# A change to a kernel

A Trainium2 kernel in raw Bass. Each change is traced through the code before it is run; then its result is given, and at the end why.

## The inputs

From the reference program:

~~~python
D_MODEL = 2048
BATCH = 1
SEQ = 256
DEPTH = 2
N_A_LAYERS = DEPTH // 2
N_B_LAYERS = DEPTH - N_A_LAYERS
S5_WIDTH = D_MODEL
S5_GROUP = 16
S5_GROUPS = S5_WIDTH // S5_GROUP
S5_STATE = 64
DT_MIN = 1e-3
DT_MAX = 1e-1
FOX_HEAD_DIM = 128
FOX_HEADS = D_MODEL // FOX_HEAD_DIM
FOX_WIDTH = FOX_HEADS * FOX_HEAD_DIM
Q_BLOCK = 128
RMS_EPS = 1e-6
NEG_INF = -1e30
F32 = jnp.float32
CHUNK = 64
EPS = 1e-6
NEG_INF_2 = -1e30
ROPE_BASE = 10000.0
RET_HEADS = 8
RET_DK = 128
RET_DV = 256
RET_QK_W = RET_HEADS * RET_DK
RET_V_W = RET_HEADS * RET_DV
MLA_HEADS = 16
MLA_Q_RANK = 512
MLA_KV_RANK = 512
MLA_NOPE = 128
MLA_ROPE = 64
MLA_DV = 128
MLA_V_W = MLA_HEADS * MLA_DV
N_BRANCH = 2
IN_SPLITS = (RET_QK_W, RET_QK_W, RET_V_W, RET_V_W, MLA_Q_RANK, MLA_KV_RANK, MLA_ROPE, MLA_V_W, N_BRANCH * D_MODEL)
D_IN = 2 * RET_QK_W + 2 * RET_V_W + MLA_Q_RANK + MLA_KV_RANK + MLA_ROPE + MLA_V_W + N_BRANCH * D_MODEL
_drawn_inputs = setup_inputs
def setup_inputs(seed=0):
    out = dict(first_inputs(seed))
    for name, value in second_inputs(seed + 1).items():
        if name != "x":
            out[name + "_2"] = value
    return out
def setup_inputs(seed=0):
    import zlib
    import numpy as np
    out = dict(_drawn_inputs(seed))
    spreads = {}
    factors = {'s5_a_re': 8.0,
     's5_b_glu': 8.0,
     'kv_norm': 3.648,
     'b_mod_2': 8.0,
     'g_norm_2': 8.0,
     'g_cq_2': 8.0,
     'g_ckv_2': 8.0,
     'w_uq_2': 5.787,
     'g_final_2': 2.82}
    for name, (base, spread) in spreads.items():
        noise = np.random.default_rng([zlib.crc32(name.encode()), seed]).standard_normal(out[name].shape)
        drawn = base * np.exp(spread * noise) if base else spread * noise
        out[name] = __import__('jax').numpy.asarray(drawn.astype(out[name].dtype))
    for name, factor in factors.items():
        out[name] = (out[name] * factor).astype(out[name].dtype)
    return out
~~~

## The kernel

This version passes the check below. Parts that the changes do not touch are left out, as marked.

~~~python
from contextlib import ExitStack
import math
import numpy as np
import concourse.bass as bass
from concourse import mybir
F32 = mybir.dt.float32
F32R = mybir.dt.float32r
I32 = mybir.dt.int32
ALU = mybir.AluOpType
ACT = mybir.ActivationFunctionType
AXX = mybir.AxisListType.X
P = 128
T = 256
D = 2048
KT = D // P
# ... lines 16 to 22 left out
FOX_H, MLA_H, RET_H = 16, 16, 8
FOX_SCALE = 128 ** -0.5
MLA_SCALE = (128 + 64) ** -0.5
HG = 4
MLA_G = MLA_H // HG
# ... lines 28 to 30 left out
MOD_STEPS = KT
MOD_CHUNKS = 3 * D // MODW
FIRST_JOBS = [("u", 16), ("z", 16), ("glu", 16), ("s5out", 16), ("k", 16), ("v", 16), ("f", 1),
# ... lines 34 to 40 stand in the diff
        for name, nb in names:
            per = 1
            if name[:2] == "uq":
# ... lines 44 to 46 left out
            tiles = nb if per == 1 else sum(per)
            jobs[(layer, name)] = (b, t, nb, per)
            b, t = b + nb, t + tiles
# ... lines 50 to 57 stand in the diff
for _l in range(2):
    VEC_AT[f"b_mod{_l}"] = KT * len(VECS) + 48 * _l
    VEC_AT[f"g_cq{_l}"] = KT * len(VECS) + 96 + 8 * _l
    VEC_AT[f"g_ckv{_l}"] = KT * len(VECS) + 96 + 8 * _l + 4
NVEC = KT * len(VECS) + 112
# ... lines 63 to 66 left out
    float((np.float32(2 * math.pi - TWO_PI_1).view(np.uint32) & np.uint32(0xFFFFF000)).view(np.float32))
TWO_PI_3 = float(np.float32(2 * math.pi - TWO_PI_1 - TWO_PI_2))
NORMS = [("pre0", 1, D), ("post0", KT, D), ("mid", 4, D), ("post1", KT, D), ("pre_l0", 4, D), ("cq0", 1, 512), ("ckv0", 1, 512),
# ... lines 70 to 76 stand in the diff
        out[name] = n
        n += k
    return out
NORM_NO = {n: i for i, (n, _, _) in enumerate(NORMS)}
SQ_BEFORE = running([(n, k) for n, k, _ in NORMS])
# ... lines 82 to 88 stand in the diff
def hybrid_program(nc, x_t, x_p, wstream, modstream, vecs, s5_adt, s5_b, s5_c, s5_cbd, s5_skip, fox_bf, positions,
                   eye, rope_inv, rope_swap, masks, decay, out):
    K = 1024
    BASE, TOP = 16512, 229344
    with ExitStack() as ctx:
        used = [BASE]
        def at(name, shape, dt, off):
            assert off + 4 * int(np.prod(shape[1:])) <= TOP, (name, off)
            return nc.alloc_sbuf_tensor_at(name, shape, dt, offset=off)
# ... lines 98 to 102 left out
        o_h, o_mod, o_stg, o_macc = take(16 * K), take(8 * K), take(8 * K), take(4 * K)
# ... lines 104 to 106 left out
        o_cr = take(16 * K)
        h = at("h", [P, KT, T], F32, o_h)
        xs = at("xs", [P, KT, 2, T], F32R, o_xs)
# ... lines 110 to 114 left out
        w1, w2, w3 = (at(f"w{i + 1}", [P, KT, T], F32, o_w[i]) for i in range(3))
# ... lines 116 to 149 left out
        vtmp = [at(f"vtmp{i}", [P, PAIRS, GC], F32, o) for i, o in
                enumerate((o_w[2] + 4 * K, o_w[2] + 8 * K, o_w[2] + 12 * K, o_w[1] + 12 * K))]
        shift = at("shift", [P, NCH], F32, o_krope)
        ycs = [at(f"ycs{g}", [P, 4, CH, 4, 2, GC], F32, o) for g, o in
               enumerate((o_xs + 24 * K, o_xs + 16 * K, o_xs + 24 * K, o_macc))]
        mask = at("mask", [P, 2, 384], F32, o_cr + 12 * K)
        dmat = at("dmat", [P, RET_H, 384], F32, o_cr)
        fcum = at("fcum", [P, 5, T], F32, o_cr)
        smx = at("smx", [P, 2, 384], F32, o_stg)
        ptx = at("ptx", [P, 2, 384], F32, o_stg + 3 * K)
        vtx = at("vtx", [P, 2, T], F32, o_stg + 6 * K)
        rvt = at("rvt", [P, 2, 2, T], F32, o_stg + 3 * K)
        cqr = at("cqr", [P, 4, T], F32, o_cr)
        ckr = at("ckr", [P, 4, T], F32, o_cr + 4 * K)
# ... lines 164 to 169 stand in the diff
        posi = at("posi", [P, T], I32, o_stg + 7 * K)
        acc = [ctx.enter_context(nc.psum_tensor(f"acc{i}", [P, 512], F32)) for i in range(2)]
        bank = [ctx.enter_context(nc.psum_tensor(f"bank{i}", [P, 512], F32)) for i in range(6)]
        ybank = [[bank[0], bank[1]], [bank[2], bank[3]]]
        away = {n: nc.dram_tensor(n, (P, KT, T), F32, kind="Internal").ap() for n in ("gated_retention", "ga_gate", "residual")}
        sems = {}
        def sem(name):
            if name not in sems:
                sems[name] = ctx.enter_context(nc.semaphore(name))
            return sems[name]
        raw_loaded = [sem(f"raw_loaded{i}") for i in range(RAW)]
        mod_loaded = [sem(f"mod_loaded{i}") for i in range(2)]
        (w_hi_done, w_lo_done, acc_done, acc_low_copied, acc_summed, mod_acc, mod_reduced, mod_added,
         x_staged, x_hi_done, x_lo_done, sq_done, sq_used, ms_ready, ms_rooted, rstd_ready, params_loaded,
# ... lines 184 to 194 left out
        def tile(buf, i):
            if isinstance(i, int):
                return buf[:, i, :]
            return buf[:, bass.ds(i, 1), :].rearrange("p a t -> p (a t)")
        def group(buf):
            return lambda g: buf[:, 4 * g:4 * g + 4, :]
# ... lines 201 to 215 left out
        def blocks_of(eng, key, block, side=None, fresh=False):
# ... lines 217 to 234 left out
        def tiles_of(key, j, s):
            b0, t0, nb, per = JOBS[key]
            if per == 1:
                return [(j + t0, s + t0, j, 0)]
            before = sum(per[:s])
# ... lines 240 to 250 stand in the diff
            b0, _, nb, _ = JOBS[key]
            return not isinstance(j, int) or b0 + j + SPL < NBLOCKS
        def pieces(key, j):
            b0, _, nb, per = JOBS[key]
            if per == 1:
                return None, True
            first, last = key[1][:2] == "uq" and j == 0, key[1][:3] == "ukv" and j == nb - 1
            return (None if first else (b0 + j - 1 + SPL, per[j])), last
# ... lines 259 to 309 left out
        def _(pool):
            pool.memset(part[:, :], 1.0 / 256).then_inc(sem("ones_set"), 1)
            pool.memset(ones_1[:, :], 1.0).then_inc(sem("ones_set"), 1)
            pool.wait_ge(x_lo_done, SPLIT_BEFORE["pre0"] + 4)
# ... lines 314 to 337 left out
        def _(act):
            link = linked(act, "act_step")
            def split_hi(n, s):
                slot = s % RAW
                act.wait_ge(raw_loaded[slot], n * 4 + (16 - 4 * slot))
                act.activation(whi[s % SPL][:, :], raw[slot][:, :], ACT.Copy).then_inc(w_hi_done, 1)
# ... lines 344 to 349 left out
            def project(key, side=None, held=False):
                b0 = JOBS[key][0]
                def one(j, s):
                    piece, whole = pieces(key, j)
                    for t, par, _, q in tiles_of(key, j, s):
                        if piece:
                            hi_piece(*piece, q)
                        act.wait_ge(acc_done, t + 1)
                        if key == (None, "z"):
                            z_copy(j, t)
                            continue
                        if positive(j, t - 1):
                            act.wait_ge(acc_summed, t - 1)
                        act.activation(acctmp[:, par % 2, :], acc[par % 2][:, T:2 * T], ACT.Copy).then_inc(acc_low_copied, 1)
                    if whole and split_ahead(key, j) and not (held and j == JOBS[key][2] - 1):
                        split_hi(j + (b0 + SPL), b0 + s + SPL)
                blocks_of(act, key, one, side)
            def z_copy(j, t):
# ... lines 368 to 371 left out
                act.activation(tile(w2, j), acc[t % 2][:, 0:T], ACT.Copy).then_inc(acc_summed, 1)
            def split_held(key):
                n = JOBS[key][0] + JOBS[key][2] - 1 + SPL
                split_hi(n, n)
# ... lines 376 to 390 left out
            def split_x(name, src, dst, tiles, groups=None, key=None):
                if tiles:
                    act.wait_ge(acc_done, tiles)
                for g in groups or range(SPLIT_GROUPS[name]):
                    if key:
                        act.wait_ge(sem("x_released"), released(key, g))
                    if name in STAGED_BEFORE:
                        act.wait_ge(x_staged, STAGED_BEFORE[name] + g + 1)
                    act.activation(dst[:, 4 * g:4 * g + 4, 0, :], src(g), ACT.Copy).then_inc(x_hi_done, 1)
# ... lines 400 to 403 left out
            def attend_slot(a0, k, heads):
                if k + 1 < heads:
                    i, a = k + 1, a0 + k + 1
                    act.wait_ge(sem("att_max"), a + 1)
                    for n, (lo, hi) in enumerate(((0, 128), (128, 384))):
                        last = act.activation(smx[:, i % 2, lo:hi], smx[:, i % 2, lo:hi], ACT.Exp,
                                              bias=stat[:, i % 2, 2 + n:3 + n], accum_out=stat[:, i % 2, 4 + n:5 + n])
                    last.then_inc(sem("att_exp"), 1)
                if 0 <= k - 1 < heads:
                    i, a = k - 1, a0 + k - 1
                    act.wait_ge(sem("att_turned"), a + 1)
                    if a >= 2:
                        act.wait_ge(sem("att_out"), a - 1)
                    act.activation(ptx[:, i % 2, :], bank[2][:, 0:384], ACT.Copy)
                    act.activation(vtx[:, i % 2, :], bank[3][:, 0:256], ACT.Copy).then_inc(sem("att_copied"), 1)
# ... lines 419 to 430 left out
            for k in range(KT):
                last = act.activation(h[:, k, :], h[:, k, :], ACT.Copy, scale=vcol("norm_pre0")(k))
                if k % 4 == 3:
                    last.then_inc(sem("x_scaled"), 1)
# ... lines 435 to 452 left out
            def take_b(g, i):
# ... lines 454 to 456 left out
                for m in range(2):
                    last = act.activation(bt[:, d, r, :, 64 * m:64 * m + 64], src[:, :, 64 * m:64 * m + 64], ACT.Copy,
                                          scale=half_mask(m))
                last.then_inc(sem("bt_ready"), 1)
            def take_k(g):
                act.wait_ge(sem("k_done"), 4 * (g + 1))
                src = bank[2][:, :].rearrange("p (d k c) -> p d k c", d=CH, k=4)
                for m in range(2):
                    c = slice(GC * m, GC * m + GC)
                    last = act.activation(kc[:, g, :, :, c], src[:, :, :, c], ACT.Copy, scale=half_mask(m))
                last.then_inc(sem("k_copied"), 1)
            def spread_k(g):
# ... lines 469 to 473 left out
                for j in range(4):
                    rows = slice(32 * j, 32 * j + 32)
                    last = act.activation(k128[rows, :, :, rows], kc[rows, g, :, :, :], ACT.Copy)
# ... lines 477 to 492 left out
            def z_side(j):
# ... lines 494 to 501 left out
                if j == 8:
                    act.activation(cact[:, :], vec[:, VEC_AT["c"]:VEC_AT["c"] + KT], ACT.Sigmoid).then_inc(sem("c_sigmoid"), 1)
# ... lines 504 to 508 left out
            def take_yc(g):
# ... lines 510 to 512 left out
                for m in range(2):
                    last = act.activation(ycs[g][:, 0:2, :, :, m, :].rearrange("p t s j c -> p (t s j) c"),
                                          ybank[g % 2][0][:, :].rearrange("p (n c) -> p n c", c=GC), ACT.Copy, scale=row_mask(m))
                last.then_inc(sem("yc_first"), 1)
# ... lines 517 to 519 left out
            def gelu_hi(g):
                act.wait_ge(sem("gelu_done"), g + 1)
                act.activation(xs[:, 4 * g:4 * g + 4, 0, :], group(w1)(g), ACT.Copy).then_inc(x_hi_done, 1)
            act.wait_ge(acc_done, 32)
# ... lines 524 to 537 left out
            def glu_gate(g, tiles=range(4)):
                act.wait_ge(acc_summed, JOBS[(None, "glu")][1] + 4 * g + tiles[-1] + 1)
# ... lines 540 to 545 left out
            def glu_side(j):
                if j < 4:
                    if j >= 2:
                        act.wait_ge(sem("z_used"), j - 1)
                    act.activation(stg_half(j), group(w2)(j), ACT.Sigmoid).then_inc(sem("z_gate"), 1)
# ... lines 551 to 559 left out
            project((None, "s5out"), side=square_tile("post0", w3, acc_summed, JOBS[(None, "s5out")][1]))
            root("post0")
            for g in range(4):
                if g >= 2:
                    act.wait_ge(sq_used, SQ_BEFORE["mid"] + g - 1)
                act.wait_ge(sem("residual"), g + 1)
# ... lines 566 to 569 left out
            act.wait_ge(x_lo_done, SPLIT_BEFORE["kv"] + 4)
# ... lines 571 to 582 left out
            def forget(j):
                if j == 0:
                    act.wait_ge(sem("forget_in"), 1)
                    link(act.activation(fcum[0:FOX_H, 1, :], fcum[0:FOX_H, 0, :], ACT.Abs))
                    act.activation(fcum[0:FOX_H, 1, :], fcum[0:FOX_H, 1, :], ACT.Exp, scale=-1.0).then_inc(sem("forget_exp"), 1)
                if j == 1:
                    act.wait_ge(sem("forget_1p"), 1)
                    act.activation(fcum[0:FOX_H, 1, :], fcum[0:FOX_H, 1, :], ACT.Ln).then_inc(sem("forget_ln"), 1)
            project((None, "q"), side=forget)
            act.wait_ge(acc_summed, JOBS[(None, "foxz")][1])
            for g in range(4):
                act.activation(group(w3)(g), group(w3)(g), ACT.Copy, scale=FOX_SCALE).then_inc(sem("q_scaled"), 1)
            attend_slot(0, -1, FOX_H)
            def z_gate(g):
                act.wait_ge(acc_summed, JOBS[(None, "foxz")][1] + 4 * g + 4)
                if g:
                    act.wait_ge(sem("silu_used"), g)
                act.activation(zsig[:, :, :], group(w1)(g), ACT.Sigmoid).then_inc(sem("silu_gate"), 1)
# ... lines 601 to 607 left out
            act.wait_ge(acc_done, JOBS[(None, "foxout")][1])
            for g in range(4):
                act.wait_ge(sem("silu_used"), g + 1)
                act.activation(xs[:, 4 * g:4 * g + 4, 0, :], group(w3)(g), ACT.Copy).then_inc(x_hi_done, 1)
            project((None, "foxout"), side=square_tile("post1", w1, acc_summed, JOBS[(None, "foxout")][1]))
            root("post1")
            for l in range(2):
                silu0, gates0 = 4 + 8 * l, 8 * l
                if l == 0:
                    for g in range(4):
                        if g >= 2:
                            act.wait_ge(sq_used, SQ_BEFORE["pre_l0"] + g - 1)
                        act.wait_ge(sem("residual"), 4 + g + 1)
# ... lines 621 to 626 left out
                act.dma_start(away["residual"], h[:, :, :]).then_inc(sem("residual_away"), 16)
# ... lines 628 to 638 left out
                def norm_side(j):
                    g = j // 4
                    if j % 4 == 0:
                        act.wait_ge(sem("gn_centred"), 4 * l + g + 1)
                        act.activation(stg_half(0), group(w2)(g), ACT.Square).then_inc(sem("gn_squared"), 1)
# ... lines 644 to 646 left out
                    if j % 4 == 2:
                        act.activation(group(w3)(g), group(w3)(g), ACT.Sigmoid).then_inc(sem("ga_gate"), 1)
                    if j == 15:
                        act.wait_ge(sem("ga_gate"), 4 * l + 4)
                        act.dma_start(away["ga_gate"], w3[:, :, :]).then_inc(sem("ga_away"), 16)
                act.wait_ge(acc_summed, JOBS[(l, "rg")][1])
                project((l, "rg"), side=norm_side)
                def silu_side(j):
                    if j == 0:
                        act.wait_ge(acc_summed, JOBS[(l, "cq")][1])
# ... lines 657 to 659 left out
                    act.activation(stg_half(j), group(w1)(j), ACT.Sigmoid).then_inc(sem("silu_gate"), 1)
                project((l, "cq"), side=silu_side)
                def cq_side(j):
                    if j == 0:
                        act.wait_ge(sem("silu_used"), silu0 + 4)
                        act.dma_start(away["gated_retention"], w2[:, :, :]).then_inc(sem("gated_away"), 16)
# ... lines 666 to 673 left out
                def mg_side(j):
                    if j == 0:
                        squares(f"ckv{l}", lambda g: ckr[:, :, :], lambda g: stg_half(0))
                    if j == 1:
                        root(f"ckv{l}")
                        split_x(f"ckv{l}", lambda g: ckr[:, :, :], cks, 0)
                    if j % 4 == 3:
# ... lines 681 to 683 left out
                        act.wait_ge(acc_summed, JOBS[(l, "mg")][1] + 4 * g + 4)
                        act.activation(stg_half(g), group(w2)(g), ACT.Sigmoid).then_inc(sem("silu_gate"), 1)
                project((l, "mg"), side=mg_side)
                a0 = FOX_H + MLA_H * l
# ... lines 688 to 721 stand in the diff
            root("final")
        @block.vector
        def _(dve):
# ... lines 725 to 747 left out
            def last_mod_step(key):
                if key in MOD_JOBS:
                    mod_step(MOD_JOBS.index(key), MOD_STEPS - 1, MOD_STEPS - 1)
            def project(key, dest, rows=P, side=None, turn=lambda ap: ap, held=False):
                b0, _, nb, _ = JOBS[key]
                mod = MOD_JOBS.index(key) if key in MOD_JOBS else None
                if mod is not None:
                    if mod:
                        dve.wait_ge(mod_reduced, 4 * mod)
                    dve.memset(modacc[:, :], 0.0).then_inc(mod_acc, 1)
                def one(j, s):
                    if mod is not None and not (held and j == nb - 1):
                        mod_step(mod, j, s)
                    piece, whole = pieces(key, j)
                    for t, par, jt, q in tiles_of(key, j, s):
                        if piece:
                            lo_piece(*piece, q)
                        if key == (None, "z"):
                            dve.wait_ge(acc_done, t + 1)
                            continue
                        dve.wait_ge(acc_low_copied, t + (1 if key == (None, "u") else 1 - 16))
                        dve.tensor_tensor(out=dest(jt), in0=turn(acc[par % 2][0:rows, 0:T]), in1=turn(acctmp[0:rows, par % 2, :]),
                                          op=ALU.add).then_inc(acc_summed, 1)
                    if whole and split_ahead(key, j) and not (held and j == JOBS[key][2] - 1):
                        split_lo(j + (b0 + SPL), b0 + s + SPL)
                blocks_of(dve, key, one, side or (None if key != (None, "s5out") else (lambda j: None)))
                if mod is not None:
                    dve.wait_ge(mod_reduced, 4 * (mod + 1))
                    l, c = divmod(mod, MOD_CHUNKS)
                    b = VEC_AT[f"b_mod{l}"] + 8 * c
                    dve.tensor_tensor(out=modv[l][:, 8 * c:8 * c + 8], in0=bank[5][:, 0:8], in1=vec[:, b:b + 8],
                                      op=ALU.add).then_inc(mod_added, 1)
                    dve.wait_ge(mod_added, mod + 1)
            def split_held(key):
                n = JOBS[key][0] + JOBS[key][2] - 1 + SPL
                split_lo(n, n)
# ... lines 784 to 790 left out
            def split_x(name, src, dst, g):
                dve.wait_ge(x_hi_done, SPLIT_BEFORE[name] + g + 1)
                dve.tensor_tensor(out=dst[:, 4 * g:4 * g + 4, 1, :], in0=src(g), in1=dst[:, 4 * g:4 * g + 4, 0, :].bitcast(F32),
                                  op=ALU.subtract).then_inc(x_lo_done, 1)
            normed = [0]
            def norm_split(name, src, scale, shift=None, staged=stg_half, dst=xs, first=0, stage_only=False, upto=None):
                n, g0 = SPLIT_GROUPS[name], SPLIT_BEFORE[name]
                for g in range(2 if stage_only else upto or n + 1):
                    if first <= g < n:
                        if g >= 2:
                            dve.wait_ge(x_lo_done, g0 + g - 1)
# ... lines 802 to 814 left out
            def add_normed(src, scale, total):
                for g in range(5):
# ... lines 817 to 819 left out
                    if g:
                        dve.wait_ge(sem("post_scaled"), KT * total + 4 * g)
                        dve.tensor_tensor(out=group(h)(g - 1), in0=group(h)(g - 1), in1=group(src)(g - 1), op=ALU.add
                                          ).then_inc(sem("residual"), 1)
                dve.wait_ge(sem("residual"), 4 * total + 4)
# ... lines 825 to 834 left out
            def tt(out_, a, b, op):
                return dve.tensor_tensor(out=out_, in0=a, in1=b, op=op)
# ... lines 837 to 842 left out
            def attend_slot(a0, k, heads, scale, kind, finish):
                if k + 1 < heads:
                    i, a = k + 1, a0 + k + 1
                    dve.wait_ge(sem("att_scores"), a + 1)
                    if a >= 2:
                        dve.wait_ge(sem("att_turned"), a - 1)
                    link(dve.scalar_tensor_tensor(out=smx[:, i % 2, :], in0=bank[i % 2][:, 0:384], scalar=scale,
                                                  in1=mask[:, kind, :], op0=ALU.mult, op1=ALU.add))
                    dve.reduce_max(stat[:, i % 2, 0:1], smx[:, i % 2, 0:128], AXX)
                    link(dve.reduce_max(stat[:, i % 2, 1:2], smx[:, i % 2, 128:384], AXX))
                    dve.tensor_scalar(stat[:, i % 2, 2:4], stat[:, i % 2, 0:2], -1.0, None, ALU.mult).then_inc(sem("att_max"), 1)
                if 0 <= k < heads:
                    i, a = k, a0 + k
                    dve.wait_ge(sem("att_exp"), a + 1)
                    link(dve.reciprocal(stat[:, i % 2, 6:8], stat[:, i % 2, 4:6]))
                    dve.tensor_scalar(smx[:, i % 2, 0:128], smx[:, i % 2, 0:128], stat[:, i % 2, 6:7], None, ALU.mult)
                    dve.tensor_scalar(smx[:, i % 2, 128:384], smx[:, i % 2, 128:384], stat[:, i % 2, 7:8], None, ALU.mult
                                      ).then_inc(sem("att_probs"), 1)
                if 0 <= k - 2 < heads:
                    i, a = k - 2, a0 + k - 2
                    dve.wait_ge(sem("att_out"), a + 1)
                    finish(i, bank[4 + i % 2][:, 0:T]).then_inc(sem("att_stored"), 1)
# ... lines 865 to 901 left out
            for g in range(5):
                if g < 4:
                    dve.wait_ge(sem("x_scaled"), g + 1)
                    if g >= 2:
                        dve.wait_ge(x_lo_done, SPLIT_BEFORE["pre0"] + g - 1)
# ... lines 907 to 1018 left out
            def take_yc(g):
# ... lines 1020 to 1022 left out
                for m in range(2):
                    last = dve.tensor_scalar(ycs[g][:, 2:4, :, :, m, :].rearrange("p t s j c -> p (t s j) c"),
# ... lines 1025 to 1045 left out
            def glu_mul(g):
                dve.wait_ge(sem("glu_gate"), g + 1)
                tt(group(w1)(g), group(w1)(g), group(w3)(g), ALU.mult).then_inc(x_staged, 1)
# ... lines 1049 to 1064 left out
            project((None, "glu"), lambda j: tile(w3, j), side=before_last(glu_side, gated_early), held=True)
# ... lines 1066 to 1069 left out
            project((None, "s5out"), lambda j: tile(w3, j).rearrange("p (c s) -> p s c", s=CH),
                    turn=lambda ap: ap.rearrange("p (s c) -> p s c", s=CH))
# ... lines 1072 to 1094 left out
            def forget(j):
                if j == 0:
                    dve.tensor_scalar(F[0], krope[0:FOX_H, :], bfv[:, :], None, ALU.add).then_inc(sem("forget_in"), 1)
# ... lines 1098 to 1113 left out
            def fox_slot(k):
                attend_slot(0, k, FOX_H, 1.0, 0, lambda i, o: dve.tensor_copy(w3[:, i, :], o))
            def z_mul(g):
                dve.wait_ge(sem("att_stored"), 4 * g + 4)
# ... lines 1118 to 1123 left out
            project((None, "foxz"), lambda j: tile(w1, j), side=fox_side)
# ... lines 1125 to 1133 left out
            for l in range(2):
# ... lines 1135 to 1148 left out
                project((l, "rv"), lambda j: tile(w2, j), side=rope_side)
# ... lines 1150 to 1167 left out
                project((l, "ga"), lambda j: tile(w3, j), side=ret_side)
                pair = lambda ap: ap.rearrange("p (a b) t -> p a b t", a=2)
                vst = stg[:, 1, 0:2, :]
                def norm_side(j):
                    g = j // 4
                    n = 4 * l + g + 1
                    if j % 4 == 0:
                        dve.wait_ge(sem("gn_mean"), n)
                        mean = bank[0][:, :].rearrange("p (a b t) -> p a b t", a=2, b=1).to_broadcast([P, 2, 2, T])
                        tt(pair(group(w2)(g)), pair(group(w2)(g)), mean, ALU.subtract).then_inc(sem("gn_centred"), 1)
# ... lines 1178 to 1181 left out
                    if j % 4 == 2:
# ... lines 1183 to 1185 left out
                        tt(pair(group(w2)(g)), pair(group(w2)(g)), vb, ALU.mult).then_inc(sem("gn_normed"), 1)
                project((l, "rg"), lambda j: tile(w1, j), side=norm_side)
                dve.wait_ge(sem("gn_normed"), 4 * l + 4)
                project((l, "cq"), lambda j: tile(cqr, j),
                        side=lambda j: silu_mul(silu0, j, group(w1)(j), stg_half(j), group(w2)(j)))
# ... lines 1191 to 1193 left out
                project((l, "ckv"), lambda j: tile(ckr, j), side=lambda j: latent("cq", cqr, cqs) if j == 2 else None)
                project((l, "kr"), lambda j: krope[:, :])
                def mg_side(j):
# ... lines 1197 to 1201 left out
                    if j % 4 == 3:
                        g = j // 4
                        dve.wait_ge(sem("silu_gate"), silu0 + 4 + g + 1)
                        tt(group(w2)(g), group(w2)(g), stg_half(g), ALU.mult).then_inc(sem("silu_used"), 1)
                dve.wait_ge(sem("gated_away"), 16 * (l + 1))
                project((l, "mg"), lambda j: tile(w2, j), side=mg_side)
                dve.wait_ge(sem("silu_used"), silu0 + 8)
                a0 = FOX_H + MLA_H * l
                def mla_slot(k):
                    attend_slot(a0, k, MLA_H, MLA_SCALE, 1, lambda i, o: tt(w2[:, i, :], w2[:, i, :], o, ALU.mult))
                for g in range(MLA_G):
# ... lines 1213 to 1215 left out
                        dve.wait_ge(rope_done, u)
                        rope(u, bank[5][:, j * T:(j + 1) * T], head_tile(g, 4 + j).rearrange("p (a t) -> p a t", a=1),
                             rstd[:, :].rearrange("p (a t) -> p a t", a=1), 1, 1)
# ... lines 1219 to 1249 stand in the diff
                        if j % 2:
                            ins.then_inc(x_staged, 1)
                        else:
                            ins.then_inc(sem("merged_half"), 1)
                def merged_lo(g):
                    dve.wait_ge(sem("merged_half"), 4 * l + g + 1)
# ... lines 1256 to 1267 stand in the diff
                    dve.scalar_tensor_tensor(out=h[:, j, :], in0=w2[:, j, :], scalar=mv[:, 2 * KT + j:2 * KT + j + 1],
                                             in1=h[:, j, :], op0=ALU.mult, op1=ALU.add).then_inc(sem("h_updated"), 1)
                project((l, "out"), lambda j: tile(w2, j), side=residual_side)
                dve.wait_ge(sem("h_updated"), KT * (l + 1))
            rms("final")
            for i in range(KT):
                last = dve.scalar_tensor_tensor(out=w1[:, i, :], in0=h[:, i, :], scalar=vcol("g_final")(i), in1=rstd[:, :],
                                                op0=ALU.mult, op1=ALU.mult)
            last.then_inc(sem("result_ready"), 1)
        @block.tensor
        def _(pe):
            def project(key, x_split, fresh=None, cols=P, kts=KT, side=None, before_mod=None):
                b0 = JOBS[key][0]
                def one(j, s):
                    pe.wait_ge(w_lo_done, j + (b0 + 1))
                    w = (b0 + s) % SPL
                    for t, par, _, q in tiles_of(key, j, s):
                        if positive(j, t - 1):
                            pe.wait_ge(acc_summed, t - 1)
                        for k in range(kts):
                            if fresh and isinstance(j, int) and j == 0 and q == 0 and k % 4 == 0:
                                pe.wait_ge(x_lo_done, SPLIT_BEFORE[fresh] + k // 4 + 1)
# ... lines 1290 to 1303 left out
                        mm.then_inc(acc_done, 1)
                blocks_of(pe, key, one, side, fresh)
                if key in MOD_JOBS:
                    mod = MOD_JOBS.index(key)
                    pe.wait_ge(mod_acc, (MOD_STEPS + 1) * (mod + 1))
                    if before_mod:
                        pe.wait_ge(*before_mod)
# ... lines 1311 to 1333 left out
            def attend_slot(a0, k, heads, scores, value):
                if k + 1 < heads:
                    i, a = k + 1, a0 + k + 1
                    if a >= 2:
                        pe.wait_ge(sem("att_max"), a - 1)
                    scores(i, bank[i % 2]).then_inc(sem("att_scores"), 1)
                if 0 <= k - 1 < heads:
                    i, a = k - 1, a0 + k - 1
                    if a:
                        pe.wait_ge(sem("att_copied"), a)
                    for m in range(2):
                        pe.transpose(bank[3][:, m * P:(m + 1) * P], value(i)[:, m * P:(m + 1) * P], ident[:, :])
                    pe.wait_ge(sem("att_probs"), a + 1)
                    for m in range(3):
                        mm = pe.transpose(bank[2][:, m * P:(m + 1) * P], smx[:, i % 2, m * P:(m + 1) * P], ident[:, :])
                    mm.then_inc(sem("att_turned"), 1)
                if 0 <= k - 2 < heads:
                    i, a = k - 2, a0 + k - 2
                    pe.wait_ge(sem("att_copied"), a + 1)
                    if a >= 2:
                        pe.wait_ge(sem("att_stored"), a - 1)
                    o = bank[4 + i % 2]
                    pe.matmul(o[:, 0:T], vtx[:, i % 2, 0:P], ptx[:, i % 2, 0:T], start=True, stop=False, skip_group_check=True)
                    pe.matmul(o[:, P:T], vtx[:, i % 2, P:T], ptx[:, i % 2, T:384], start=False, stop=True,
                              skip_group_check=True).then_inc(sem("att_out"), 1)
# ... lines 1359 to 1397 left out
            def ends(g):
                pe.wait_ge(acc_summed, 4 * g + 4)
# ... lines 1400 to 1478 left out
            unrolled = lambda j: None
# ... lines 1480 to 1484 left out
            project((None, "k"), xs, fresh="kv")
            project((None, "v"), xs)
            project((None, "f"), xs, cols=FOX_H)
            project((None, "q"), xs, fresh="pre1")
            pe.wait_ge(sem("q_scaled"), 4)
            pe.wait_ge(sem("cum_ready"), 1)
            def fox_scores(i, b):
                sel = ident[:, i:i + 1]
                for n, (lo, m) in enumerate(((0, P), (P, T))):
                    o = b[:, lo:lo + m]
                    pe.matmul(o, w3[:, i, n * P:(n + 1) * P], w1[:, i, 0:m], start=True, stop=False)
# ... lines 1496 to 1507 stand in the diff
            for l in range(2):
                if l == 0:
                    pe.wait_ge(ms_ready, NORM_NO["pre_l0"])
                    rms("pre_l0", stg_half)
                project((l, "rq"), xs, fresh=f"pre_l{l}")
                project((l, "rk"), xs)
                def rope_side(j):
                    if j % 2:
                        u = j // 2
                        if u == 0:
                            pe.wait_ge(acc_summed, JOBS[(l, "rv")][1])
# ... lines 1519 to 1547 left out
                                       start=False, stop=True, skip_group_check=True)
                    mm.then_inc(sem("ret_out"), 1)
                def ret_side(j):
# ... lines 1551 to 1557 stand in the diff
                            ret_result(j // 2 - 1)
                    if j == 15:
                        ret_result(RET_H - 1)
                project((l, "ga"), xs, side=ret_side, before_mod=(sem("ret_stored"), RET_H * (l + 1)))
                def norm_side(j):
                    g = j // 4
                    if j % 4 == 0:
                        pe.wait_ge(sem("ret_stored"), RET_H * (l + 1))
                        src, b, done = group(w2)(g), bank[0], sem("gn_mean")
# ... lines 1567 to 1580 left out
                def mg_side(j):
                    if j == 1:
                        rms(f"ckv{l}", lambda g: stg_half(0))
                    if j == 2:
                        pe.wait_ge(acc_summed, JOBS[(l, "mg")][1])
                        rope(bank[4][:, 0:T], krope[:, :], 1)
                project((l, "mg"), xs, side=mg_side)
                a0 = FOX_H + MLA_H * l
                def mla_scores(i, b):
                    g, m = divmod(i, HG)
                    if m == 0:
                        pe.wait_ge(acc_summed, JOBS[(l, f"ukv{g}")][1] + 8)
                        pe.wait_ge(rope_done, ROPE_L * l + 11 + 2 * g)
                    half = slice(64 * (m % 2), 64 * (m % 2) + 64)
                    for n, (lo, w) in enumerate(((0, P), (P, T))):
# ... lines 1596 to 1599 left out
                mla_slot = lambda k: attend_slot(a0, k, MLA_H, mla_scores, lambda i: head_tile(i // HG, 10 + i % HG))
                for g in range(MLA_G):
                    project((l, f"uq{g}"), cqs, fresh=f"cq{l}" if g == 0 else None, kts=4)
                    def q_rope(j):
                        if j == 0:
                            pe.wait_ge(acc_summed, JOBS[(l, f"uq{g}")][1] + 6)
# ... lines 1606 to 1619 stand in the diff
        engines.close()
_INS = ["x_t", "x_p", "wstream", "modstream", "vecs", "s5_adt", "s5_b", "s5_c", "s5_cbd", "s5_skip", "fox_bf", "positions",
        "eye", "rope_inv", "rope_swap", "masks", "decay"]
def shape_constants():
# ... lines 1624 to 1629 left out
    for j, dim in enumerate((128, 64)):
# ... lines 1631 to 1655 left out
def blocks(w):
    k, n = w.shape
    t = w.reshape(k // P, P, n // P, P).transpose(2, 1, 0, 3).reshape(n // P, P, k)
    if k == D:
        return t
    per = D // k
    t = np.concatenate([t, np.zeros((-len(t) % per, P, k), t.dtype)])
    return t.reshape(-1, per, P, k).transpose(0, 2, 1, 3).reshape(-1, P, D)
# ... lines 1664 to 1667 left out
def lay_out(x, norm_pre, norm_post, s5_w_in, s5_a_re, s5_a_im, s5_log_dt, s5_b_re, s5_b_im, s5_c_re, s5_c_im, s5_d,
# ... lines 1669 to 1699 left out
    stream = [blocks(s5_w_in[0]), blocks(s5_w_glu[0]), blocks(s5_w_out[0]), blocks(w[:, 0:D]), blocks(w[:, D:2 * D]),
              narrow(w[:, 2 * D:]), blocks(fox_w_in[0]), blocks(fox_w_out[0])]
    for l in range(2):
        w = w_in_2[l]
        cut = np.cumsum([0, 1024, 1024, 2048, 2048, 512, 512, 64, 2048, 2048, 2048])
        rq, rk, rv, rg, cq, ckv, kr, mg, ga, gb = (w[:, cut[i]:cut[i + 1]] for i in range(10))
        stream += [blocks(m) for m in (rq, rk, rv, ga, rg, cq, ckv, np.concatenate([kr, kr], axis=1), mg)]
        uq = w_uq_2[l].reshape(512, MLA_H, 192)
        ukv = w_ukv_2[l].reshape(512, MLA_H, 256)
        for g in range(MLA_G):
            hs = slice(HG * g, HG * g + HG)
# ... lines 1711 to 1717 stand in the diff
                                     for l in range(2)])
    return a
def kernel(**inputs):
# ... lines 1721 to 1726 left out
    out = nc.dram_tensor("out_0", (P, KT, T), F32, kind="ExternalOutput").ap()
# ... lines 1728 to 1731 left out
~~~

## The check

Each version is built for the chip and then run in the instruction-level simulator with its race detector on. The run must end, and the outputs must be finite and agree with the reference within bounds. A version can fail by a data race, a semaphore race, a deadlock, NaN or inf, wrong values, a read of memory that it has not written, or a refusal by the build. The simulator fills memory that was never written with NaN and refuses most reads of bytes that still belong to an earlier tile.

## Change 1, to the kernel above

~~~diff
--- before.py
+++ after.py
@@ -34,7 +34,7 @@
               ("q", 16), ("foxz", 16), ("foxout", 16)]
 LAYER_JOBS = ([("rq", 8), ("rk", 8), ("rv", 16), ("ga", 16), ("rg", 16), ("cq", 4), ("ckv", 4), ("kr", 1), ("mg", 16)]
               + [(f"{n}{g}", nb) for g in range(MLA_G) for n, nb in (("uq", 2), ("ukv", 2), ("gb", HG))]
-              + [("mlaproj", 16), ("retproj", 16), ("out", 16)])
+              + [("retproj", 16), ("mlaproj", 16), ("out", 16)])
 def plan():
     jobs, b, t = {}, 0, 0
     for layer, names in ((None, FIRST_JOBS), (0, LAYER_JOBS), (1, LAYER_JOBS)):
@@ -50,8 +50,8 @@
     return jobs, b
 JOBS, NBLOCKS = plan()
 GLU_BLOCK = JOBS[(None, "glu")][0]
-MOD_JOBS = [(None, n) for n in ("glu", "s5out", "k", "v", "q", "foxz")] + \
-           [(0, n) for n in ("rv", "ga", "rg", "mg", "mlaproj", "retproj")]
+MOD_JOBS = [(None, n) for n in ("glu", "s5out", "k", "v", "q")] + \
+           [(0, n) for n in ("rv", "ga", "mg", "retproj", "mlaproj")] + [(1, "rv"), (1, "mg")]
 VECS = ["norm_pre0", "norm_pre1", "norm_post0", "norm_post1", "kv_norm", "s5_d", "b_glu", "g_final",
         "g_norm0", "g_norm1", "c"]
 VEC_AT = {n: KT * i for i, n in enumerate(VECS)}
@@ -70,7 +70,7 @@
          ("pre_l1", KT, D), ("cq1", 1, 512), ("ckv1", 1, 512), ("final", KT, D)]
 SPLITS = [("pre0", 4), ("gelu", 4), ("s5gated", 4), ("kv", 4), ("pre1", 4), ("foxgated", 4)] + \
          [(f"{n}{l}", g) for l in range(2) for n, g in
-          (("pre_l", 4), ("cq", 1), ("ckv", 1), ("mlagated", 4), ("retgated", 4), ("merged", 4))]
+          (("pre_l", 4), ("cq", 1), ("ckv", 1), ("retgated", 4), ("mlagated", 4), ("merged", 4))]
 def running(pairs):
     out, n = {}, 0
     for name, k in pairs:
@@ -82,7 +82,7 @@
 SPLIT_BEFORE = running(SPLITS)
 STAGED_BEFORE = running([(n, g) for n, g in SPLITS if n[:-1] not in ("mlagated", "retgated") and n not in ("gelu", "foxgated")])
 NSQUARES = {n: k for n, k, _ in NORMS}
-RELEASES = [(None, "glu"), (None, "f")] + [(l, n) for l in range(2) for n in ("mlaproj", "retproj")]
+RELEASES = [(None, "glu"), (None, "f")] + [(l, n) for l in range(2) for n in ("gb3", "retproj", "mlaproj")]
 OVER = {n: f for n, _, f in NORMS}
 SPLIT_GROUPS = dict(SPLITS)
 ROPE_L = 8 + 1 + 2 * MLA_G
@@ -164,6 +164,7 @@
         cqs = at("cqs", [P, 4, 2, T], F32R, o_h)
         cks = at("cks", [P, 4, 2, T], F32R, o_h + 8 * K)
         qkv_b = at("qkv_b", [P, 12, T], F32, o_cr)
+        ga_w = at("ga_w", [P, KT, T], F32, o_cr)
         stg_tiles = at("stg_tiles", [P, 8, T], F32, o_stg)
         zsig = at("zsig", [P, 4, T], F32, o_cr + 6 * K)
         angs = [at(f"angs{i}", [P, T], F32, o_stg + i * K) for i in range(4)]
@@ -240,11 +241,11 @@
             return [(t0 + before + q, t0 + before + q, before + q, q) for q in range(per[s])]
         def released(key, g):
             return 3 * RELEASES.index(key) + g + 1
-        def before_last(side, early):
+        def before_last(side, early, last=KT - 1):
             def at_block(j):
                 if side:
                     side(j)
-                if j == KT - 2:
+                if j == last - 1:
                     early()
             return at_block
         def split_ahead(key, j):
@@ -688,34 +689,36 @@
                 for g in range(MLA_G):
                     project((l, f"uq{g}"))
                     project((l, f"ukv{g}"))
-                    project((l, f"gb{g}"), side=lambda j: attend_slot(a0, HG * g + j - 1, MLA_H))
-                attend_slot(a0, MLA_H - 1, MLA_H)
-                attend_slot(a0, MLA_H, MLA_H)
-                act.wait_ge(acc_done, JOBS[(l, "mlaproj")][1])
-                for g in range(4):
-                    act.wait_ge(sem("att_stored"), a0 + 4 * g + 4)
-                    act.activation(xs[:, 4 * g:4 * g + 4, 0, :], group(w2)(g), ACT.Copy).then_inc(x_hi_done, 1)
-                def back_side(j):
-                    if j < 4:
-                        act.activation(group(w3)(j), group(w3)(j), ACT.Sigmoid).then_inc(sem("gb_gate"), 1)
-                    if j == 0:
-                        act.wait_ge(sem("gated_away"), 16 * (l + 1))
-                        act.wait_ge(x_lo_done, SPLIT_BEFORE[f"mlagated{l}"] + 4)
-                        act.dma_start(w2[:, :, :], away["gated_retention"]).then_inc(sem("gated_back"), 16)
-                    if j == 1:
-                        act.dma_start(h[:, :, :], away["residual"]).then_inc(sem("residual_back"), 16)
+                    if g < MLA_G - 1:
+                        project((l, f"gb{g}"), side=lambda j: attend_slot(a0, HG * g + j - 1, MLA_H))
                 def ret_early():
                     act.wait_ge(sem("gated_back"), 16 * (l + 1))
-                    split_x(f"retgated{l}", group(w2), xs, 0, range(3), (l, "mlaproj"))
-                project((l, "mlaproj"), side=before_last(back_side, ret_early), held=True)
-                split_x(f"retgated{l}", group(w2), xs, JOBS[(l, "retproj")][1], (3,))
-                split_held((l, "mlaproj"))
-                def ga_side(j):
-                    if j == 4:
-                        act.wait_ge(sem("mla_weighed"), 4 * (l + 1))
-                        act.dma_start(w3[:, :, :], away["ga_gate"]).then_inc(sem("ga_back"), 16)
-                project((l, "retproj"), side=before_last(ga_side, lambda: split_x(
-                    f"merged{l}", group(w1), xs, 0, range(3), (l, "retproj"))))
+                    split_x(f"retgated{l}", group(h), xs, 0, range(3), (l, "gb3"))
+                act.wait_ge(acc_done, JOBS[(l, "gb3")][1])
+                act.wait_ge(sem("gated_away"), 16 * (l + 1))
+                act.dma_start(h[:, :, :], away["gated_retention"]).then_inc(sem("gated_back"), 16)
+                project((l, "gb3"), side=before_last(lambda j: attend_slot(a0, MLA_H - HG + j - 1, MLA_H), ret_early, HG - 1),
+                        held=True)
+                split_x(f"retgated{l}", group(h), xs, JOBS[(l, "retproj")][1], (3,))
+                split_held((l, "gb3"))
+                def back_side(j):
+                    if j < 2:
+                        attend_slot(a0, MLA_H - 1 + j, MLA_H)
+                    if j == 2:
+                        act.wait_ge(x_lo_done, SPLIT_BEFORE[f"retgated{l}"] + 4)
+                        act.dma_start(h[:, :, :], away["residual"]).then_inc(sem("residual_back"), 16)
+                    if j == 5:
+                        act.wait_ge(sem("att_stored"), a0 + MLA_H)
+                        act.wait_ge(sem("ga_away"), 16 * (l + 1))
+                        act.dma_start(ga_w[:, :, :], away["ga_gate"]).then_inc(sem("ga_back"), 16)
+                    if 6 <= j < 10:
+                        act.activation(group(w3)(j - 6), group(w3)(j - 6), ACT.Sigmoid).then_inc(sem("gb_gate"), 1)
+                project((l, "retproj"), side=before_last(back_side, lambda: split_x(
+                    f"mlagated{l}", group(w2), xs, 0, range(3), (l, "retproj"))), held=True)
+                split_x(f"mlagated{l}", group(w2), xs, JOBS[(l, "mlaproj")][1], (3,))
+                split_held((l, "retproj"))
+                project((l, "mlaproj"), side=before_last(None, lambda: split_x(
+                    f"merged{l}", group(w1), xs, 0, range(3), (l, "mlaproj"))))
                 split_x(f"merged{l}", group(w1), xs, JOBS[(l, "out")][1], (3,))
                 nxt = "pre_l1" if l == 0 else "final"
                 project((l, "out"), side=square_tile(nxt, h, sem("h_updated"), KT * l))
@@ -1219,31 +1222,41 @@
                     project((l, f"ukv{g}"), lambda j: head_tile(g, 6 + j), side=q_rope)
                     if g == 0:
                         dve.wait_ge(sem("ga_away"), 16 * (l + 1))
-                    project((l, f"gb{g}"), lambda j: w3[:, HG * g + j, :], side=lambda j: mla_slot(HG * g + j - 1))
-                for k in range(MLA_H - 1, MLA_H + 2):
-                    mla_slot(k)
-                dve.wait_ge(sem("att_stored"), a0 + MLA_H)
-                for g in range(4):
-                    split_x(f"mlagated{l}", group(w2), xs, g)
+                    if g < MLA_G - 1:
+                        project((l, f"gb{g}"), lambda j: w3[:, HG * g + j, :], side=lambda j: mla_slot(HG * g + j - 1))
                 def ret_early():
-                    last_mod_step((l, "mlaproj"))
                     dve.wait_ge(sem("gated_back"), 16 * (l + 1))
                     for g in range(3):
-                        split_x(f"retgated{l}", group(w2), xs, g)
-                project((l, "mlaproj"), lambda j: tile(w1, j), side=before_last(None, ret_early), held=True)
-                split_x(f"retgated{l}", group(w2), xs, 3)
-                split_held((l, "mlaproj"))
-                dve.wait_ge(acc_summed, JOBS[(l, "retproj")][1])
+                        split_x(f"retgated{l}", group(h), xs, g)
+                project((l, "gb3"), lambda j: w3[:, MLA_H - HG + j, :],
+                        side=before_last(lambda j: mla_slot(MLA_H - HG + j - 1), ret_early, HG - 1), held=True)
+                split_x(f"retgated{l}", group(h), xs, 3)
+                split_held((l, "gb3"))
+                def mla_early():
+                    last_mod_step((l, "retproj"))
+                    for g in range(3):
+                        split_x(f"mlagated{l}", group(w2), xs, g)
+                def slot_side(j):
+                    if j < 3:
+                        mla_slot(MLA_H - 1 + j)
+                    if j == 3:
+                        dve.wait_ge(sem("att_stored"), a0 + MLA_H)
+                project((l, "retproj"), lambda j: tile(w1, j), side=before_last(slot_side, mla_early), held=True)
+                split_x(f"mlagated{l}", group(w2), xs, 3)
+                split_held((l, "retproj"))
+                dve.wait_ge(acc_summed, JOBS[(l, "mlaproj")][1])
+                dve.wait_ge(x_lo_done, SPLIT_BEFORE[f"mlagated{l}"] + 4)
                 def merge_side(j):
+                    if j == 0:
+                        dve.wait_ge(sem("ga_back"), 16 * (l + 1))
                     if j < 4:
-                        dve.wait_ge(sem("gb_gate"), 4 * l + j + 1)
-                        tt(group(w1)(j), group(w1)(j), group(w3)(j), ALU.mult).then_inc(sem("mla_weighed"), 1)
+                        tt(group(w1)(j), group(w1)(j), group(ga_w)(j), ALU.mult).then_inc(sem("ret_weighed"), 1)
                     if j == 8:
-                        dve.wait_ge(sem("ga_back"), 16 * (l + 1))
-                        dve.wait_ge(sem("mla_weighed"), 4 * (l + 1))
+                        dve.wait_ge(sem("gb_gate"), 4 * (l + 1))
+                        dve.wait_ge(sem("ret_weighed"), 4 * (l + 1))
                     if j >= 8:
                         t = 2 * (j - 8)
-                        dve.wait_ge(acc_summed, JOBS[(l, "retproj")][1] + t + 2)
+                        dve.wait_ge(acc_summed, JOBS[(l, "mlaproj")][1] + t + 2)
                         two = lambda b: b[:, t:t + 2, :]
                         link(tt(two(w3), two(w3), two(w2), ALU.mult))
                         ins = tt(two(w1), two(w1), two(w3), ALU.add)
@@ -1256,12 +1269,12 @@
                     dve.wait_ge(x_staged, STAGED_BEFORE[f"merged{l}"] + g + 1)
                     split_x(f"merged{l}", group(w1), xs, g)
                 def merged_early():
-                    last_mod_step((l, "retproj"))
+                    last_mod_step((l, "mlaproj"))
                     for g in range(3):
                         merged_lo(g)
-                project((l, "retproj"), lambda j: tile(w2, j), side=before_last(merge_side, merged_early), held=True)
+                project((l, "mlaproj"), lambda j: tile(w2, j), side=before_last(merge_side, merged_early), held=True)
                 merged_lo(3)
-                split_held((l, "retproj"))
+                split_held((l, "mlaproj"))
                 dve.wait_ge(sem("residual_back"), 16 * (l + 1))
                 def residual_side(j):
                     dve.wait_ge(acc_summed, JOBS[(l, "out")][1] + j + 1)
@@ -1496,12 +1509,11 @@
                     pe.matmul(o, fcum[:, 2, n * P:(n + 1) * P], sel.to_broadcast([P, m]), start=False, stop=False)
                     mm = pe.matmul(o, sel.to_broadcast([P, P]), fcum[:, 4, 0:m], start=False, stop=True)
                 return mm
-            pe.wait_ge(mod_added, 5)
+            pe.wait_ge(mod_added, MOD_JOBS.index((None, "q")) + 1)
             fox_slot = lambda k: attend_slot(0, k, FOX_H, fox_scores, lambda i: w2[:, i, :])
             fox_slot(-1)
-            project((None, "foxz"), xs, side=fox_slot, before_mod=(sem("att_stored"), FOX_H - 2))
+            project((None, "foxz"), xs, side=fox_slot)
             fox_slot(FOX_H)
-            pe.wait_ge(mod_added, 6)
             fox_slot(FOX_H + 1)
             project((None, "foxout"), xs, fresh="foxgated", side=sum_side("post1"))
             sum_tile("post1", KT - 1)
@@ -1551,7 +1563,7 @@
                     if j == 0:
                         pe.wait_ge(rope_done, ROPE_L * l + 8)
                         pe.wait_ge(acc_summed, JOBS[(l, "ga")][1])
-                        pe.wait_ge(mod_added, 7)
+                        pe.wait_ge(mod_added, MOD_JOBS.index((l, "rv")) + 1)
                     if j % 2 == 0:
                         ret_score(j // 2)
                         if j:
@@ -1606,14 +1618,15 @@
                             if g:
                                 pe.wait_ge(sem("att_stored"), a0 + HG * g - 4)
                             else:
-                                pe.wait_ge(mod_added, 10)
+                                pe.wait_ge(mod_added, MOD_JOBS.index((l, "mg")) + 1)
                         rope(bank[5][:, j * T:(j + 1) * T], head_tile(g, 4 + j), 1)
                     project((l, f"ukv{g}"), cks, fresh=f"ckv{l}" if g == 0 else None, kts=4, side=q_rope)
                     project((l, f"gb{g}"), xs, side=lambda j: mla_slot(HG * g + j - 1))
-                for k in range(MLA_H - 1, MLA_H + 2):
-                    mla_slot(k)
-                project((l, "mlaproj"), xs, fresh=f"mlagated{l}", before_mod=(sem("att_stored"), a0 + MLA_H), side=unrolled)
-                project((l, "retproj"), xs, fresh=f"retgated{l}", side=unrolled)
+                def slot_side(j):
+                    if j < 3:
+                        mla_slot(MLA_H - 1 + j)
+                project((l, "retproj"), xs, fresh=f"retgated{l}", side=slot_side, before_mod=(sem("att_stored"), a0 + MLA_H))
+                project((l, "mlaproj"), xs, fresh=f"mlagated{l}", side=unrolled)
                 nxt = "pre_l1" if l == 0 else "final"
                 project((l, "out"), xs, fresh=f"merged{l}", side=sum_side(nxt))
                 sum_tile(nxt, KT - 1)
@@ -1711,7 +1724,7 @@
             stream.append(blocks(np.concatenate([uq[:, hs, 0:128].reshape(512, -1), uq[:, hs, 128:].reshape(512, -1)], axis=1)))
             stream.append(blocks(np.concatenate([ukv[:, hs, 0:128].reshape(512, -1), ukv[:, hs, 128:].reshape(512, -1)], axis=1)))
             stream.append(blocks(gb[:, HG * P * g:HG * P * (g + 1)]))
-        stream += [blocks(w_mla_proj_2[l]), blocks(w_ret_proj_2[l]), blocks(w_out_2[l])]
+        stream += [blocks(w_ret_proj_2[l]), blocks(w_mla_proj_2[l]), blocks(w_out_2[l])]
     a["wstream"] = np.concatenate(stream)
     assert len(a["wstream"]) == NBLOCKS
     a["modstream"] = np.concatenate([w_mod_2[l].reshape(KT, P, MOD_CHUNKS, MODW).transpose(2, 0, 1, 3).reshape(-1, P, MODW)
~~~

### Trace

Step 1, inventory.
- LAYER_JOBS and `stream`: retproj moves ahead of mlaproj.
- MOD_JOBS: foxz and (0,"rg") leave; (1,"rv") and (1,"mg") enter; the two projections swap.
- SPLITS: retgated precedes mlagated. RELEASES gains "gb3".
- `ga_w`: new, [P,16,256] F32 at `o_cr`. `before_last` gains `last`.
- ACT: gated retention returns into h, retgated split during gb3, attention tail inside retproj, ga gate DMA into `ga_w`, sigmoid of w3 at j 6 to 9.
- DVE: matching splits and slots; `ret_weighed` replaces `mla_weighed`; retproj into w1, mlaproj into w2.
- PE: waits on `mod_added` by index; foxz loses `before_mod`; tail slots inside retproj.

Step 2, modulation. MOD_JOBS has 5+5+2 = 12 entries. `b_mod` has 48 columns and a chunk takes 8, so six chunks per layer. Mods 0..5 (glu, s5out, k, v, q, (0,rv)) serve layer 0; mods 6..11 serve layer 1. The gate columns are `2*KT + j`, chunks 4 and 5. Layer 0 chunk 5 ends in (0,rv), before (0,out). Layer 1 chunks 0..3 end in (0,mlaproj), before pre_l1 is consumed; chunks 4 and 5 end in (1,rv) and (1,mg), before (1,out). All these jobs have 16 blocks, matching MOD_STEPS.

Step 3, bank[5]. Attention uses `bank[4 + i % 2]`. The q reduction is read by DVE at mod 4, and PE waits for 5 before fox slots. Foxz no longer reduces, so its removed wait for 6 has no reader to protect. For retention the waits are 6 (l=0) and 11 (l=1); before q_rope they are 8 and 12. Each equals that job's index plus one. Retproj keeps `before_mod=(att_stored, a0+MLA_H)`. Bank[5] stays ordered.

Step 4, h as the landing place. cqs is 4·2·256·4 = 8 KiB at `o_h`, cks 8 KiB after it, so h covers both. Could PE still read them? The DMA follows `act.wait_ge(acc_done, JOBS[(l, "gb3")][1])`, which counts every uq3 and ukv3 tile; those are their last projections. The DRAM side is covered by `gated_away`. Both ACT and DVE wait `gated_back` before reading h. Residual returns at retproj j=2 after `x_lo_done` reaches retgated+4, so both reads of h are over.

Step 5, xs overwritten during gb3. At j=2 ACT runs slot 13, then waits `x_released` for gb3 groups 0..2, before serving block 3. Can PE reach block 3? It needs `acc_summed` only through block 1, which DVE has done. The waits of PE's slot 13 (`att_max`, `att_probs`, `att_copied`, `att_stored`) are all met by earlier ACT and DVE slots or their slot 13. Group 3 waits for all gb3 tiles through `JOBS[(l,"retproj")][1]`. The PE release increments stand in left-out lines; (None,"f") with one block was already a release. RELEASES order gb3, retproj, mlaproj equals execution order, as does SPLITS order for `x_hi_done` and `x_lo_done`. No cycle appears.

Step 6, attention tail. gb3 gives slots 11, 12, 13, 14 on all three engines; retproj gives 15, 16 on ACT and 15, 16, 17 on PE and DVE. ACT's slot 17 would do nothing. PE slot 17 needs `att_copied` a0+16 from ACT's slot 16. ACT's j=5 wait for `att_stored` a0+16 is met by DVE at j=2. Retproj writes w1 while slots finish; `head_tile` is left out, but heads 14 and 15 have only their value tiles left to read, in slots 15 and 16. The whole chain progresses.

Step 7, w2 and w3. ACT's mlagated split of w2 at j=14 follows the j=5 wait for every store. DVE overwrites w2 in mlaproj only after `x_lo_done` mlagated+4. The sigmoids on w3 at j=6..9 follow acc_summed waits past gb3's tiles; DVE reads w3 after `gb_gate` 4(l+1). w1 becomes ret·ga, then adds mla·gb: the same mathematical sum. `last_mod_step((l,"retproj"))` does nothing for l=1, since that job is not a mod job.

Step 8, `ga_w` bytes. It spans `o_cr` to `o_cr`+16 KiB. Under it lie qkv_b (0 to 12 KiB), dmat (0 to 12 KiB), fcum, zsig, cqr and ckr, and `mask = at("mask", [P, 2, 384], F32, o_cr + 12 * K)`, 3 KiB at 12 to 15 KiB. For qkv_b, `att_stored` a0+16 before the DMA closes the reuse: every matmul and transpose of the layer is finished. For mask, the current layer's DVE reads are also finished, so there is no race there.

Step 9, mask afterwards. Is it needed again? Layer 1's slots read `in1=mask[:, kind, :]` with kind 1, through `attend_slot(a0, k, MLA_H, MLA_SCALE, 1, ...)`. In layer 0 the DMA puts ga gate tiles 12 to 14 exactly over it: tile 12 starts at 12 KiB, and kind 1 occupies 13.5 to 15 KiB, in tiles 13 and 14. Those values are sigmoids between 0 and 1, in place of a mask that should hide positions.

Step 10, who rewrites mask? No changed line does. The load itself is in left-out lines, so a reload per layer cannot be excluded. Among the printed layer buffers before the change, qkv_b stopped at 12 KiB, dmat at 12 KiB, zsig at 10 KiB, ckr at 8 KiB: none touched mask, so one load sufficed for fox and both layers. dmat, by contrast, is overwritten by qkv_b and must be reloaded. Its reload's wait is likewise unseen, so a race between it and `ga_w` stays open.

Step 11, consequence with a single load. Layer 1 scores get offsets in (0,1), so future positions enter the softmax. The maximum, exponent and reciprocal stay finite. DVE waited `ga_back`, so the later mask reads are ordered after the DMA: no race, no unwritten bytes. The output moves by far more than rounding.

Step 12, weighing. Reordering, releases, modulation indices and the use of h hold on the printed lines. The overlap of `ga_w` with mask is the strongest suspicion: certain on every schedule if mask is loaded once, harmless if it is reloaded after layer 0. The dmat reload racing `ga_w` ranks second. The forecast is finite but wrong values from layer 1's attention, with real uncertainty because the loads are unseen.

Verdict before the run: it gives wrong values (chance of passing: 40 in 100).

### Result

The version read memory that it had not written, or went out of bounds.

~~~text
RuntimeError: Attempt to read data for sbuf tensor mask_119 (id: 76) accessed memory that's potentially conflicting with
  - ga_w_131 (line 97, 
~~~

## Trying a fix

Steps 8 to 10 found this. The message's mask_119 is `mask`, its id 76, and ga_w_131 is `ga_w`, placed over 12 to 15 KiB of `o_cr`; the line 97 belongs to ga_w's entry, which is cut there. The repair tried here keeps mask intact: h can take the gate, then the residual.

~~~diff
--- before.py
+++ after.py
@@ -165,5 +165,4 @@
         cks = at("cks", [P, 4, 2, T], F32R, o_h + 8 * K)
         qkv_b = at("qkv_b", [P, 12, T], F32, o_cr)
-        ga_w = at("ga_w", [P, KT, T], F32, o_cr)
         stg_tiles = at("stg_tiles", [P, 8, T], F32, o_stg)
         zsig = at("zsig", [P, 4, T], F32, o_cr + 6 * K)
@@ -707,9 +706,8 @@
                     if j == 2:
                         act.wait_ge(x_lo_done, SPLIT_BEFORE[f"retgated{l}"] + 4)
-                        act.dma_start(h[:, :, :], away["residual"]).then_inc(sem("residual_back"), 16)
+                        act.wait_ge(sem("ga_away"), 16 * (l + 1))
+                        act.dma_start(h[:, :, :], away["ga_gate"]).then_inc(sem("ga_back"), 16)
                     if j == 5:
                         act.wait_ge(sem("att_stored"), a0 + MLA_H)
-                        act.wait_ge(sem("ga_away"), 16 * (l + 1))
-                        act.dma_start(ga_w[:, :, :], away["ga_gate"]).then_inc(sem("ga_back"), 16)
                     if 6 <= j < 10:
                         act.activation(group(w3)(j - 6), group(w3)(j - 6), ACT.Sigmoid).then_inc(sem("gb_gate"), 1)
@@ -718,5 +716,9 @@
                 split_x(f"mlagated{l}", group(w2), xs, JOBS[(l, "mlaproj")][1], (3,))
                 split_held((l, "retproj"))
-                project((l, "mlaproj"), side=before_last(None, lambda: split_x(
+                def residual_back(j):
+                    if j == 4:
+                        act.wait_ge(sem("ret_weighed"), 4 * (l + 1))
+                        act.dma_start(h[:, :, :], away["residual"]).then_inc(sem("residual_back"), 16)
+                project((l, "mlaproj"), side=before_last(residual_back, lambda: split_x(
                     f"merged{l}", group(w1), xs, 0, range(3), (l, "mlaproj"))))
                 split_x(f"merged{l}", group(w1), xs, JOBS[(l, "out")][1], (3,))
@@ -1251,5 +1253,5 @@
                         dve.wait_ge(sem("ga_back"), 16 * (l + 1))
                     if j < 4:
-                        tt(group(w1)(j), group(w1)(j), group(ga_w)(j), ALU.mult).then_inc(sem("ret_weighed"), 1)
+                        tt(group(w1)(j), group(w1)(j), group(h)(j), ALU.mult).then_inc(sem("ret_weighed"), 1)
                     if j == 8:
                         dve.wait_ge(sem("gb_gate"), 4 * (l + 1))
~~~

Without `ga_w` no changed line writes over mask. The gate enters h after `x_lo_done` retgated+4, DVE reads it after `ga_back`, and the residual follows `ret_weighed` 4(l+1), still before DVE's `residual_back` wait. The new wait at j 4 depends on DVE's sides 0 to 3, as the old `mla_weighed` wait did. Space shrinks. The remaining risk is a fault in layer 1 that the stopped run hid, or one resting on left-out reloads. Chance of passing: 80 in 100.

The patched version passed the check.

The pass shows that the refused read is gone; the patched version was not run on a chip. The patch cures the fault: no write of the gate lands on `mask`. It gives up the separate landing place, so the residual's return waits for `ret_weighed`. "Space shrinks" is false: `ga_w` was laid by offset over bytes of `o_cr` already taken, and removing it frees nothing. `ga_w` spans all 16 KiB at `o_cr`; 12 to 15 KiB is only its overlap with `mask`.

## Why change 1 failed

Rule, from the check and the message: the simulator refuses most reads of bytes that now belong to another tensor, so order alone does not make such a read legal. Before the change, no printed layer buffer at `o_cr` reached past `o_cr + 12 * K`, which protected `mask` between layers. That the failing read is in layer 1's attention is likely; the message gives no time. The load of `mask` stands in left-out lines; the refusal shows that no reload had put back the bytes before that read.

A chip would be harmed: by the code's addresses, layer 1 would add gate values to its scores instead of the mask. Not run.

The trace in hindsight. The trace found the cause in steps 8 to 10; the class was wrong. Step 11 says "no race, no unwritten bytes" and goes on to finite wrong values, which step 12 then forecasts. It assumed that the read would execute. The check states that the simulator "refuses most reads of bytes that still belong to an earlier tile"; a tensor placed by offset, written under `ga_w` and read as `mask`, should have been tested against that sentence. The refusal comes before any output can be compared.

Two slips decided nothing. Step 3 says that retproj keeps `before_mod`, but the diff moves it there from mlaproj. Step 8 says that every matmul of the layer is finished, but those of mlaproj and out are still to come.

Step 10's second suspicion, a `dmat` reload racing `ga_w`, was not confirmed. The failing run stopped at `mask` and named no such race, and the patched version has no `ga_w` left to race with.

Step 12's "certain on every schedule if mask is loaded once" holds for the overlap.

To carry over. When a new buffer is placed by offset over old ones, add up its end address and find every overlapped buffer that is read after the new one is written, without being rewritten under its own name in between. Under this simulator most such reads are refused before their values count.
